# A change to a kernel

A Trainium2 kernel in Tile. Each change is traced through the code before it is run; then its result is given, and at the end why.

## The inputs

From the reference program:

~~~python
D_MODEL = 1024
BATCH = 1
SEQ = 1024
DEPTH = 1
D_MIX = D_MODEL
D_CONV = D_MIX // 2
CONV_GROUPS = 8
D_GLA = D_MIX - D_CONV
GLA_HEADS = 4
HEAD_V = D_GLA // GLA_HEADS
HEAD_K = HEAD_V // 2
D_GLA_K = GLA_HEADS * HEAD_K
GATE_RANK = 16
GATE_NORMALIZER = 16.0
CHUNK = 64
D_FF = 2816
CONV_WIDTH = 3
EPS = 1e-6
SPLIT_SIZES = (D_CONV, D_CONV, D_CONV,
               D_GLA_K, D_GLA_K, D_GLA, D_GLA,
               GATE_RANK, GATE_RANK)
D_IN = sum(SPLIT_SIZES)
kernel_name = "hybrid_shortconv_gla_convffn_encoder"
_drawn_inputs = setup_inputs
def setup_inputs(seed: int = 0) -> dict:
    key = jax.random.key(seed)
    ks = jax.random.split(key, 20)
    f32 = jnp.float32
    nrm = lambda k, shape, scale: jax.random.normal(k, shape, f32) * scale
    gain = lambda k, shape: 1.0 + 0.05 * jax.random.normal(k, shape, f32)
    return {
        "x": jax.random.normal(ks[0], (BATCH, SEQ, D_MODEL), f32),
        "norm_mix_pre": gain(ks[1], (DEPTH, D_MODEL)),
        "norm_mix_post": gain(ks[2], (DEPTH, D_MODEL)),
        "norm_ffn_pre": gain(ks[3], (DEPTH, D_MODEL)),
        "norm_ffn_post": gain(ks[4], (DEPTH, D_MODEL)),
        "w_in": nrm(ks[5], (DEPTH, D_MODEL, D_IN), D_MODEL ** -0.5),
        "conv_a": nrm(ks[6], (DEPTH, CONV_WIDTH, D_CONV), CONV_WIDTH ** -0.5),
        "gate_up_fwd": nrm(ks[7], (DEPTH, GATE_RANK, D_GLA_K), GATE_RANK ** -0.5),
        "gate_bias_fwd": nrm(ks[8], (DEPTH, D_GLA_K), 0.1),
        "gate_up_bwd": nrm(ks[9], (DEPTH, GATE_RANK, D_GLA_K), GATE_RANK ** -0.5),
        "gate_bias_bwd": nrm(ks[10], (DEPTH, D_GLA_K), 0.1),
        "gla_head_norm": gain(ks[11], (DEPTH, HEAD_V)),
        "w_out": nrm(ks[12], (DEPTH, D_MIX, D_MODEL), D_MIX ** -0.5),
        "w_up": nrm(ks[13], (DEPTH, D_MODEL, 2 * D_FF), D_MODEL ** -0.5),
        "conv_ffn": nrm(ks[14], (DEPTH, CONV_WIDTH, 2 * D_FF), CONV_WIDTH ** -0.5),
        "w_down": nrm(ks[15], (DEPTH, D_FF, D_MODEL), D_FF ** -0.5),
    }
def setup_inputs(seed=0):
    import zlib
    import numpy as np
    out = dict(_drawn_inputs(seed))
    spreads = {}
    factors = {'gate_bias_fwd': 4.621, 'gate_bias_bwd': 4.306}
    for name, (base, spread) in spreads.items():
        noise = np.random.default_rng([zlib.crc32(name.encode()), seed]).standard_normal(out[name].shape)
        drawn = base * np.exp(spread * noise) if base else spread * noise
        out[name] = jnp.asarray(drawn.astype(out[name].dtype))
    for name, factor in factors.items():
        out[name] = (out[name] * factor).astype(out[name].dtype)
    return out
~~~

## The kernel

This version passes the check below. Parts that the changes do not touch are left out, as marked.

~~~python
from contextlib import ExitStack
import concourse.bass as bass
import concourse.tile as tile
from concourse import mybir
from concourse.masks import make_identity
from concourse._compat import with_exitstack
F32 = mybir.dt.float32
F32R = mybir.dt.float32r
I32 = mybir.dt.int32
AF = mybir.ActivationFunctionType
ALU = mybir.AluOpType
PSUM = bass.MemoryType.PSUM
DRAM = bass.MemoryType.DRAM
P = 128
D = 1024
L = 1024
KT = D // P
NT = L // P
HALF = 512
HEADS = 4
DK = 64
DV = 128
CH = 64
NC = L // CH
RANK = 16
FF = 2816
NFC = FF // P
EPS = 1e-6
O_GB, O_GC, O_GV, O_Q, O_K, O_V, O_GO, O_LR = 0, 512, 1024, 1536, 1792, 2048, 2560, 3072
VR = 544
VH = VR // 2
NQ = NFC // 2
NG = -(-NFC // 4)
N_IDLE = 26
# ... lines 35 to 55 left out
):
# ... lines 57 to 63 left out
    edge = ctx.enter_context(tc.tile_pool(name="edge", bufs=1, side="right"))
    edge.tile([P, 56], F32, tag="fill", name="fill_r")
    cpool = ctx.enter_context(tc.tile_pool(name="cpool", bufs=1))
    actp = ctx.enter_context(tc.tile_pool(name="actp", bufs=4))
    ypool = ctx.enter_context(tc.tile_pool(name="ypool", bufs=8))
    wpool = ctx.enter_context(tc.tile_pool(name="wpool", bufs=6))
    rawp = ctx.enter_context(tc.tile_pool(name="rawp", bufs=3))
    psp = ctx.enter_context(tc.tile_pool(name="psp", bufs=4, space=PSUM))
    dramp = ctx.enter_context(tc.tile_pool(name="dramp", bufs=8, space=DRAM))
    def ps_tile(name):
        return psp.tile([P, 1024], F32, tag="ps", name=name)
    def act_tile(name):
        return actp.tile([P, KT, HALF], F32R, tag="act", name=name)
    wu_d = dramp.tile([P, 4, 4, HALF], F32, tag="wud", name="wud", bufs=1)
    wu_p = {c: dramp.tile([P, 4, 4, P], F32, tag="wup", name=f"wup{c}", bufs=2) for c in (4, 5)}
    wd_d = [dramp.tile([P, 4, HALF], F32, tag="wdd", name=f"wdd{q}", bufs=NQ) for q in range(NQ)]
    def row_tile(name):
        return ypool.tile([P, D], F32, tag="y", name=name)
    def up_begin(k, tile, after):
        t = [tile(f"wu{k}{x}").rearrange("p (a n) -> p a n", a=2) for x in "gv"]
        for c, w in zip((0, FF), t):
            if after is not None:
                nc.gpsimd.tensor_copy(w[:, 0, 0:1], after)
            load = nc.gpsimd.dma_start(out=w, in_=w_up[:, k::4, c : c + HALF])
        loads.append(load)
        return t
    def block_sums(ag, av):
        nc.gpsimd.tensor_add(av[:, 1], av[:, 0], av[:, 1])
        nc.gpsimd.tensor_sub(av[:, 0], ag[:, 0], av[:, 0])
        nc.gpsimd.tensor_sub(ag[:, 0], av[:, 1], ag[:, 0])
        nc.gpsimd.tensor_sub(ag[:, 1], ag[:, 1], ag[:, 0])
    def up_end(k, ag, av):
        block_sums(ag, av)
        nc.gpsimd.dma_start(out=wu_d[:, 1:3, k, :], in_=av)
        nc.gpsimd.dma_start(out=wu_d[:, 0:4:3, k, :], in_=ag)
    def pair_begin(c, tile, after):
        t = [tile(f"wp{c}{x}") for x in "gv"]
        for o, w in zip((c, NFC + c), t):
            if after is not None:
                nc.gpsimd.tensor_copy(w[:, 0:1], after)
            v = w.rearrange("p (k n) -> p k n", n=P)
            for ks in (slice(0, 4), slice(4, KT)):
                load = nc.gpsimd.dma_start(out=v[:, ks], in_=w_up[:, ks, o * P : (o + 1) * P])
        loads.append(load)
        return [w.rearrange("p (a n) -> p a n", a=2) for w in t]
    def pair_end(c, ag, av):
        block_sums(ag, av)
        nc.gpsimd.dma_start(out=wu_p[c][:, 1:3].rearrange("p a k n -> p a (k n)"), in_=av)
        nc.gpsimd.dma_start(out=wu_p[c][:, 0:4:3].rearrange("p a k n -> p a (k n)"), in_=ag)
    def down_begin(q, tile, after):
        w1, w2 = (tile(f"wd{2 * q + i}r") for i in range(2))
        for i, w in enumerate((w1, w2)):
            if after is not None:
                nc.gpsimd.tensor_copy(w[:, 0:1], after)
            load = nc.gpsimd.dma_start(out=w, in_=w_down[(2 * q + i) * P : (2 * q + i + 1) * P, :])
        loads.append(load)
        return w1, w2
    def down_end(q, w1, w2):
        lo, hi = slice(0, HALF), slice(HALF, D)
        nc.gpsimd.tensor_sub(w1[:, lo], w1[:, hi], w1[:, lo])
        nc.gpsimd.tensor_sub(w1[:, hi], w2[:, hi], w1[:, hi])
        nc.gpsimd.tensor_sub(w2[:, hi], w2[:, hi], w1[:, lo])
        nc.gpsimd.tensor_sub(w2[:, lo], w2[:, lo], w2[:, hi])
        for i, w in enumerate((w1, w2)):
            nc.gpsimd.dma_start(out=wd_d[q][:, 2 * i : 2 * i + 2, :].rearrange("p a t -> p (a t)"), in_=w)
    def border_tile(name):
        return wpool.tile([P, D], F32R, tag="w", name=name).bitcast(F32)
    def late_tile(name):
        return sp.tile([P, D], F32, tag="r", name=name)
# ... lines 133 to 135 left out
    def side(tile=row_tile, after=None, ahead=0):
        if jobs:
            begin, end, i = jobs.pop(0)
            begun.append((end, i, begin(i, tile, after)))
        while len(begun) > ahead:
            end, i, t = begun.pop(0)
            with tc.issue_after(loads[-1].ins) if ahead else ExitStack():
                end(i, *t)
    NPB = 21
    eps = cpool.tile([P, 1], F32, tag="eps", name="eps")
    prm = cpool.tile([P, P + NPB], F32, tag="prm", name="prm")
    ident = cpool.tile([P, P], F32, tag="ident", name="ident")
    make_identity(nc, ident)
    nc.vector.memset(eps, EPS)
    small = ctx.enter_context(tc.tile_pool(name="small", bufs=4))
    small.tile([P, 32], F32, tag="fill", name="fill_l", bufs=1)
    pinned = [False]
    def keep(ins):
        return tc.keep_in_program_order(ins) if pinned[0] else ins
    def rstd_of(ss, width, rest=None):
        n = ss.shape[1]
        v = small.tile([P, n], F32, tag=f"rv{n}", name="rv", bufs=4 if n == 1 else 2)
        a = small.tile([P, n], F32, tag=f"rs{n}", name="rs", bufs=4 if n == 1 else 2)
        t = small.tile([P, n], F32, tag=f"rt{n}", name="rt", bufs=4 if n == 1 else 2)
        bias = eps[:, 0:1] if rest is None else rest
        keep(nc.scalar.activation(a, ss, AF.Ln, bias=bias, scale=1.0 / width))
        keep(nc.vector.tensor_scalar(v, ss, 1.0 / width, bias, op0=ALU.mult, op1=ALU.add))
        keep(nc.scalar.activation(a, a, AF.Exp, scale=-0.5))
        if n == 1:
            keep(nc.vector.scalar_tensor_tensor(t, a, v[:, 0:1], a, op0=ALU.mult, op1=ALU.mult))
        else:
            nc.vector.tensor_mul(t, a, a)
            nc.vector.tensor_mul(t, t, v)
        keep(nc.vector.tensor_scalar(t, t, -0.5, 1.5, op0=ALU.mult, op1=ALU.add))
        keep(nc.vector.tensor_mul(a, a, t))
        return a
    def gain_tile(pool, g, name, bufs):
        t = pool.tile([P, D], F32, tag=name, name=name, bufs=bufs)
        nc.sync.dma_start(out=t, in_=g[0:1, :].broadcast_to([P, D]))
        return t
    def split_weight(raw, shape, name, pool=None, tag="w"):
        pool = pool or wpool
        hi = pool.tile(shape, F32R, tag=tag, name=name + "h")
        lo = pool.tile(shape, F32R, tag=tag, name=name + "l")
        nc.scalar.copy(hi, raw)
        nc.vector.tensor_sub(lo, raw, hi.bitcast(F32))
        return hi, lo
    def load_cols(pieces, name):
        n = sum(w for _, _, w in pieces)
        raw = rawp.tile([P, KT, n], F32, tag="raw", name=name + "r")
        o = 0
        for src, c0, w in pieces:
            nc.sync.dma_start(out=raw[:, :, o : o + w], in_=src[:, :, c0 : c0 + w])
            o += w
        return split_weight(raw, [P, KT, n], name)
    def act_table(name):
        tc.keep_in_program_order(nc.scalar.preload_act_table_set(name))
    def feature_chunk_halves(w, act, name, apart=False):
        wh, wl = w
        ps = ps_tile(name)
# ... lines 196 to 208 left out
    def feature_chunk(w, act, name):
        wh, wl = w
        ps = ps_tile(name)
        o = [ps[:, hf * HALF : (hf + 1) * HALF] for hf in range(2)]
        for k in range(KT):
            for a, wt in ((0, wh), (1, wh), (0, wl)):
                for hf in range(2):
                    nc.tensor.matmul(o[hf], wt[:, k, :], act[hf][a][:, k, :], start=(k == 0 and wt is wh and a == 0),
                                     stop=(k == KT - 1 and wt is wl))
            if between:
                between.pop(0)()
        return ps
# ... lines 221 to 238 left out
    def transpose_split(h, act, t, name, parts=1):
        for _ in transpose_steps(h, act, t, name, parts):
            pass
    hT = [(act_tile(f"hTh{i}"), act_tile(f"hTl{i}")) for i in range(2)]
    mix = ExitStack()
    gp = mix.enter_context(tc.tile_pool(name="gp", bufs=1))
    V = [gp.tile([P, HEADS * DV], F32, tag=f"V{t}", name=f"V{t}") for t in range(NT)]
    lrT = gp.tile([96, L], F32R, tag="lrT", name="lrT")
    up96 = gp.tile([96, HEADS, P], F32R, tag="up96", name="up96")
    gates = ExitStack()
    tp = gates.enter_context(tc.tile_pool(name="tp", bufs=1, side="right"))
    yT = [None] * KT
    def split(hi, lo, src):
        nc.scalar.copy(hi, src)
        nc.vector.tensor_sub(lo, src, hi.bitcast(F32))
    def product(o, a, b, start):
        (ah, al), (bh, bl) = a, b
        for k in range(4):
            for q, (w, m) in enumerate(((ah, bh), (ah, bl), (al, bh))):
                nc.tensor.matmul(o, w[:, k, :], m[:, k, :], start=start and k == 0 and q == 0, stop=k == 3 and q == 2,
                                 skip_group_check=True)
    def bank(name):
        return ps_tile(name)[:, 0:HALF]
    g_sums = [None] * 4
    g_last = [None] * 2
    def gate_sums(i, ps):
        sl = slice(i * P, (i + 1) * P)
        if i % 2 == 0:
            g_last[i // 2] = row_tile(f"gl{i}").rearrange("p (i k t) -> p i k t", i=2, t=P)
        last = g_last[i // 2][:, i % 2]
        g_sums[i] = row_tile(f"gs{i}").rearrange("p (k t) -> p k t", t=P)
        t3, t2 = g_sums[i][:, 0:4], g_sums[i][:, 4:8]
        nc.scalar.copy(last, ps[:, 4:8, :])
        nc.vector.tensor_sub(t3, last, ps[:, 0:4, :])
        nc.vector.tensor_add(t2, t3, hT[0][0][:, 0:4, sl].bitcast(F32))
        nc.vector.tensor_add(t2, t2, hT[0][1][:, 0:4, sl].bitcast(F32))
    def gate_sum_1(i):
        last = g_last[i // 2][:, i % 2]
        nc.vector.tensor_sub(last, last, g_sums[i][:, 4:8])
        return last
    def gate_sum_4(i):
        sl = slice(i * P, (i + 1) * P)
        t4 = g_sums[i][:, 4:8]
        nc.gpsimd.tensor_sub(t4, hT[0][0][:, 4:8, sl].bitcast(F32), t4)
        nc.gpsimd.tensor_add(t4, t4, hT[0][1][:, 4:8, sl].bitcast(F32))
        return t4
    def gate_block(pool, n, src):
        v = pool.tile([P, KT, HALF], F32R, tag="t", name=f"gt{n}").rearrange("p (a k) t -> p a k t", a=2)
        for i in range(4):
            sl = slice(i * P, (i + 1) * P)
            split(v[:, 0, :, sl], v[:, 1, :, sl], src(i))
        return v[:, 0], v[:, 1]
    def gate_load(c):
        raw = rawp.tile([P, KT, P], F32, tag="raw", name=f"go{c}r")
        nc.sync.dma_start(out=raw, in_=w_in[:, :, O_GO + c * P : O_GO + (c + 1) * P])
        return raw
    def gate_operand(raw, shape, name):
        h, l = (wpool.tile(shape, F32R, tag="w", name=f"{name}{x}") for x in "hl")
        split(h, l, raw)
        return h, l
    def gate_weights(p, rg):
        h, l = gate_operand(rg, [P, KT, P], f"go{p}")
        return (h[:, 0:4], l[:, 0:4]), (h[:, 4:8], l[:, 4:8])
    def gate_tiles(p, names):
        return [wpool.tile([P, KT, P], F32R, tag="w", name=f"gs{p}{x}") for x in names]
    def gate_sums_w(rg, rv, w):
        split(w[:, 0], w[:, 1], rv[:, 4:8])
        block_sums(*(r.rearrange("p (a k) n -> p a (k n)", a=2) for r in (rg, rv)))
        return {"a22": (w[:, 0], w[:, 1])}
    def gate_operands(s, rg, rv, tiles):
        for raw, (h, l), names in zip((rg, rv), tiles, (("s2", "s4"), ("s3", "s1"))):
            split(h, l, raw)
            for a, name in enumerate(names):
                s[name] = h[:, 4 * a : 4 * a + 4], l[:, 4 * a : 4 * a + 4]
    act_table("natural_log_exp_and_others")
    with ExitStack() as n1:
        np_ = n1.enter_context(tc.tile_pool(name="np", bufs=2))
        xts = [np_.tile([P, D], F32, tag="x", name=f"x{t}", bufs=4) for t in range(NT)]
        lr96 = np_.tile([P, NT, 96], F32R, tag="lr96", name="lr96", bufs=1)
        def load_x(t):
            nc.sync.dma_start(out=xts[t], in_=x[t * P : (t + 1) * P, :])
        def load_vr(i):
            pool = rawp if i < 3 else np_
            raw = pool.tile([P, 2, VR], F32, tag="raw", name=f"vr{i}r", bufs=3 if i < 3 else 1)
            nc.sync.dma_start(out=raw[:, :, 0:512], in_=w_in[:, 2 * i : 2 * i + 2, O_V : O_V + 512])
            nc.sync.dma_start(out=raw[:, :, 512:VR], in_=w_in[:, 2 * i : 2 * i + 2, O_LR : O_LR + 32])
            return raw
# ... lines 326 to 332 left out
        stk = np_.tile([P, 2, P], F32, tag="stk", name="stk", bufs=1)
# ... lines 334 to 341 left out
        def vr_tiles(i):
            pool = wpool if i < 3 else np_
            return [pool.tile([P, 2, VR], F32R, tag="w", name=f"vr{i}{c}") for c in "hl"]
        vrw = [vr_tiles(i) for i in range(4)]
        def split_hi(i):
            keep(nc.scalar.copy(vrw[i][0], vraw[i]))
        def split_lo(i):
            keep(nc.vector.tensor_sub(vrw[i][1], vraw[i], vrw[i][0].bitcast(F32)))
        def norm_stats(t):
            hs[t] = h = np_.tile([P, D], F32, tag="h", name=f"h{t}")
            ss = small.tile([P, 1], F32, tag="ss", name=f"ss{t}")
            keep(nc.scalar.activation(h, xts[t], AF.Square, accum_out=ss))
            return rstd_of(ss, D)
        def norm_scale(t, rs, parts=1):
            for i in range(parts):
                r = slice(i * D // parts, (i + 1) * D // parts)
                keep(nc.vector.scalar_tensor_tensor(hs[t][:, r], xts[t][:, r], rs[:, 0:1], g1[:, r],
                                                    op0=ALU.mult, op1=ALU.mult))
# ... lines 360 to 378 left out
        def take(it, n):
            for _ in range(n):
                next(it, None)
        pinned[0] = True
        idle = ps_tile("idle")[:, 0:P]
        for _ in range(N_IDLE):
            keep(nc.tensor.transpose(idle, ident, ident))
        rs = norm_stats(0)
        norm_scale(0, rs, 2)
        split_hi(0)
        split_lo(0)
# ... lines 390 to 407 left out
        order = [(k, i) for i in (0, 2, 1) for k in range(KT)]
        for t in range(1, NT):
            pv = proj_v(t, order)
            if t == 1:
                take(pv, 12)
            if t + 2 < NT:
                norm_scale(t + 2, norm_stats(t + 2))
            if t + 1 < NT:
                transpose_split(hs[t + 1], hT, t + 1, f"tx{t + 1}")
            if t + 3 < NT:
                load_x(t + 3)
            take(pv, 25)
            if t == 2:
                pinned[0] = False
            if t == 2:
                side(after=hs[t][:, 0:1])
# ... lines 424 to 428 left out
        t4 = [gate_sum_4(i) for i in range(4)]
        early = ps_tile("pga")
        pa = [early[:, p * HALF : (p + 1) * HALF] for p in range(2)]
        b1 = tuple(x[:, 0:4] for x in hT[0]), tuple(x[:, 4:8] for x in hT[0])
        cv = [row_tile(f"yT{5 + 2 * p}") for p in range(2)]
        for p in range(2):
            product(pa[p], a[p][0], b1[0], True)
        for p in range(2):
            copied = nc.scalar.copy(cv[p][:, 0:HALF], pa[p])
        pp = ps_tile("pprm")
        nc.tensor.transpose(pp[:, 0:P], stk[:, 0, :], ident)
        nc.tensor.transpose(pp[:, P : P + NPB], stk[0:NPB, 1, :], ident[0:NPB, 0:NPB])
        prm_in = nc.vector.tensor_copy(prm, pp[:, 0 : P + NPB])
        pt = ps_tile("plr")
        for t in range(NT):
            nc.tensor.transpose(pt[0:96, t * P : (t + 1) * P], lr96[:, t, :].bitcast(F32), ident)
        nc.vector.tensor_copy(lrT, pt[0:96, :])
        up_raw = np_.tile([32, HEADS, P], F32, tag="upraw", name="upraw", bufs=1)
        nc.gpsimd.memset(up_raw, 0.0)
        nc.sync.dma_start(out=up_raw[0:RANK, :, 0:DK], in_=gate_up_fwd[0].rearrange("r (h d) -> r h d", d=DK))
        nc.sync.dma_start(out=up_raw[RANK : 2 * RANK, :, DK:P], in_=gate_up_bwd[0].rearrange("r (h d) -> r h d", d=DK))
        with tc.issue_after(prm_in.ins):
            nc.vector.tensor_copy(up96[0:32], up_raw)
            nc.vector.tensor_copy(up96[32:64], up_raw)
            nc.vector.tensor_sub(up96[64:96], up_raw, up96[0:32].bitcast(F32))
    tp2 = gates.enter_context(tc.tile_pool(name="tp2", bufs=3, side="right"))
    for p in range(2):
        product(pa[p], a[p][1], b1[1], False)
    with tc.issue_after(copied.ins):
        qk0 = load_cols([(w_in, O_Q, DK), (w_in, O_K, DK)], "qk0")
    ps_qk0 = feature_chunk(qk0, hT, "pqk0")
    w = rawp.tile([P, 2, 4, P], F32R, tag="raw", name="gv0")
# ... lines 461 to 463 left out
    gT[1] = gate_block(tp2, 1, lambda i: t1[i])
    lo, hi = slice(0, HALF), slice(HALF, L)
    cg = [row_tile(f"yT{4 + 2 * p}") for p in range(2)]
    for p in range(2):
        nc.scalar.copy(cg[p][:, lo], pa[p])
    gT[3] = gate_block(tp2, 3, lambda i: g_sums[i][:, 0:4])
    gT[4] = gate_block(tp2, 4, lambda i: t4[i])
    gT[5] = tuple(x[:, 4:8] for x in hT[1])
    for p in range(2):
        w = gs[p]
        pb, pc = bank(f"pgb{p}"), bank(f"pgc{p}")
        product(pb, w["s2"], gT[2], True)
        nc.vector.tensor_add(cg[p][:, hi], cv[p][:, lo], pb)
        product(pc, w["s1"], gT[1], True)
        added = nc.vector.tensor_add(cv[p][:, hi], cv[p][:, lo], pc)
        if p == 0:
            rg, rv = gate_load(2), gate_load(3)
            w1 = wpool.tile([P, 2, 4, P], F32R, tag="w", name="gv1")
            with tc.issue_after(added.ins):
                gs.append(gate_sums_w(rg, rv, w1))
        product(pb, w["s3"], gT[3], False)
        added = nc.vector.tensor_add(cv[p][:, hi], cv[p][:, hi], pb)
        if p == 0:
            tiles = gate_tiles(1, ("2h", "2l")), gate_tiles(1, ("3h", "3l"))
            with tc.issue_after(added.ins):
                gate_operands(gs[1], rg, rv, tiles)
        product(pc, w["s4"], gT[5], False)
        nc.vector.tensor_add(cg[p][:, hi], cg[p][:, hi], pc)
        product(pb, w["a22"], gT[4], False)
        nc.vector.tensor_add(cv[p][:, lo], cv[p][:, lo], pb)
        yT[4 + 2 * p], yT[5 + 2 * p] = cg[p], cv[p]
    gates.close()
    gp = mix.enter_context(tc.tile_pool(name="gp2", bufs=1))
    def ffn_tap(t, r):
        return prm[:, t * 44 + r : t * 44 + r + 1]
    def conv_tap(t, r):
        return prm[:, 132 + t * 4 + r : 132 + t * 4 + r + 1]
    g_head = prm[:, 144:145]
    def gate_bias(h):
        return prm[:, 145 + h : 146 + h]
    mask = gp.tile([P, 2, CH], I32, tag="mask", name="mask")
    rst = gp.tile([P, NC, CH], F32, tag="rst", name="rst")
    rstv = rst.rearrange("p c i -> p (c i)")
    Am = gp.tile([P, 2, HALF], F32, tag="Am", name="Am")
    nc.gpsimd.memset(rst, 1.0)
    nc.gpsimd.memset(rst[0:DK, :, 0:1], 0.0)
    nc.gpsimd.memset(rst[DK:P, :, CH - 1 : CH], 0.0)
    mtmp = Am.rearrange("p a i -> p (a i)")[:, 0 : 2 * CH].rearrange("p (a i) -> p a i", a=2)
    nc.gpsimd.memset(mtmp, 1.0)
    for hf in range(2):
        r = slice(hf * CH, (hf + 1) * CH)
        nc.gpsimd.affine_select(out=mtmp[r, 0, :], in_=mtmp[r, 0, :], pattern=[[1, CH]], base=0,
                                channel_multiplier=-1, compare_op=ALU.is_ge, fill=0.0)
        nc.gpsimd.affine_select(out=mtmp[r, 1, :], in_=mtmp[r, 1, :], pattern=[[-1, CH]], base=0,
                                channel_multiplier=1, compare_op=ALU.is_ge, fill=0.0)
    nc.vector.tensor_copy(mask, mtmp)
    nc.gpsimd.memset(Am, 0.0)
    units = ExitStack()
    mp = units.enter_context(tc.tile_pool(name="mp", bufs=1, side="right"))
    def unit(tag, name, dt=F32, bufs=1):
        return mp.tile([P, L], dt, tag=tag, name=name, bufs=bufs)
    S = mp.tile([P, NC, DV], F32, tag="S", name="S")
    nc.vector.memset(S[0:DK, 0, :], 0.0)
    nc.vector.memset(S[DK:P, NC - 1, :], 0.0)
    last_act = [None]
    left = []
    copied, gated = {}, [None]
    def gla_head(h):
        if h:
            w = load_cols([(w_in, O_Q + h * DK, DK), (w_in, O_K + h * DK, DK)], f"qk{h}")
            ps = feature_chunk(w, hT, f"pqk{h}")
        else:
            ps = ps_qk0
        qd = unit("qd", f"qd{h}", bufs=2)
        kd = unit("kd", f"kd{h}")
        nc.scalar.activation(qd[0:DK], ps[0:DK], AF.Copy, scale=DK ** -0.5)
        nc.scalar.activation(qd[DK:P], ps[0:DK], AF.Copy, scale=DK ** -0.5)
        nc.vector.tensor_copy(kd[0:DK], ps[DK:P])
        nc.scalar.copy(kd[DK:P], ps[DK:P])
        yield
        pg = ps_tile(f"pg{h}")
        for hf in range(2):
            nc.tensor.matmul(pg[:, hf * HALF : (hf + 1) * HALF], up96[:, h, :], lrT[:, hf * HALF : (hf + 1) * HALF],
                             start=True, stop=True)
        m = unit("m", f"m{h}")
        cum = unit("cum", f"cum{h}")
        with tc.issue_after(gated[0].ins) if h == 1 else ExitStack():
            nc.scalar.activation(cum, pg, AF.Abs, bias=gate_bias(h))
        nc.vector.tensor_scalar(m, pg, gate_bias(h), 0.0, op0=ALU.add, op1=ALU.min)
        nc.scalar.activation(cum, cum, AF.Exp, scale=-1.0)
        nc.scalar.activation(cum, cum, AF.Ln, bias=1.0)
        nc.vector.tensor_sub(m, m, cum)
        nc.vector.tensor_tensor_scan(cum[0:DK], rstv[0:DK], m[0:DK], 0.0, op0=ALU.mult, op1=ALU.add)
        nc.vector.tensor_tensor_scan(cum[DK:P, ::-1], rstv[DK:P, ::-1], m[DK:P, ::-1], 0.0, op0=ALU.mult, op1=ALU.add)
        cl = small.tile([P, NC], F32, tag="cl", name=f"cl{h}", bufs=2)
        dec = small.tile([P, NC], F32, tag="dec", name=f"dec{h}", bufs=2)
        cumv = cum.rearrange("p (c i) -> p c i", i=CH)
        nc.vector.tensor_copy(cl[0:DK], cumv[0:DK, :, CH - 1])
        nc.vector.tensor_copy(cl[DK:P], cumv[DK:P, :, 0])
        s = 1.0 / 16.0
        nc.scalar.activation(dec, cl, AF.Exp, scale=s)
        kin = unit("kin", f"kin{h}")
        nc.scalar.activation(m, cum, AF.Exp, scale=s)
        nc.scalar.activation(kin, cum, AF.Exp, scale=-s)
        nc.vector.tensor_sub(cumv, cl.unsqueeze(2).to_broadcast([P, NC, CH]), cumv)
        nc.scalar.activation(cum, cum, AF.Exp, scale=s)
        nc.vector.tensor_mul(qd, qd, m)
        nc.vector.tensor_mul(kin, kin, kd)
        nc.vector.tensor_mul(cum, cum, kd)
        yield
        A = gp.tile([P, HALF], F32, tag="A", name=f"A{h}")
        tiles = {}
        def decayed():
            pk = ps_tile(f"pko{h}")
            for t in range(NT):
                nc.tensor.transpose(pk[:, t * P : (t + 1) * P], cum[:, t * P : (t + 1) * P], ident)
            tiles["koT"] = unit("koT", f"koT{h}")
            copied[h] = nc.scalar.copy(tiles["koT"], pk)
        def scores(i):
            if i == 0:
                tiles["sc"] = ps_tile(f"sc{h}")
            sc = tiles["sc"]
            for c in range(4 * i, 4 * i + 4):
                r = slice((c % 2) * CH, (c % 2 + 1) * CH)
                tk = slice(c * CH, (c + 1) * CH)
                for d in range(2):
                    dr = slice(d * DK, (d + 1) * DK)
                    o0 = d * HALF + (c // 2) * CH
                    nc.tensor.matmul(sc[r, o0 : o0 + CH], kin[dr, tk], qd[dr, tk], start=True, stop=True)
            if i == 3:
                for d in range(2):
                    nc.vector.copy_predicated(
                        Am[:, d, :].rearrange("p (c i) -> p c i", i=CH),
                        mask[:, d : d + 1, :].to_broadcast([P, NC // 2, CH]),
                        sc[:, d * HALF : (d + 1) * HALF].rearrange("p (c i) -> p c i", i=CH))
                nc.vector.tensor_add(A, Am[:, 0, :], Am[:, 1, :])
        def states(i):
            b = i // 2
            if i % 2 == 0:
                tiles["kv"] = ps_tile(f"kv{h}_{b}")
            kv = tiles["kv"]
            for c8 in range(4 * (i % 2), 4 * (i % 2) + 4):
                t = b * 4 + c8 // 2
                par = c8 % 2
                r = slice(par * CH, (par + 1) * CH)
                o0 = par * HALF + (c8 // 2) * DV
                nc.tensor.matmul(kv[:, o0 : o0 + DV], tiles["koT"][r, t * P : (t + 1) * P], V[t][r, h * DV : (h + 1) * DV],
                                 start=True, stop=True)
            if i % 2 == 0:
                return
            kvv = kv.rearrange("p (a i d) -> p a i d", a=2, d=DV)
            for par in range(2):
                lo_c = b * 8 + par
                n = 4 if lo_c + 6 + 1 <= NC - 1 else 3
                nc.scalar.copy(S[0:DK, lo_c + 1 : lo_c + 1 + 2 * n - 1 : 2, :], kvv[0:DK, par, 0:n, :])
                i0 = 1 if lo_c == 0 else 0
                c0 = lo_c + 2 * i0
                n = 4 - i0
                last_act[0] = nc.scalar.copy(S[DK:P, c0 - 1 : c0 - 1 + 2 * n - 1 : 2, :], kvv[DK:P, par, i0:4, :])
            if b == 1:
                scan()
        def step_f(c):
            nc.vector.scalar_tensor_tensor(S[0:DK, c + 1, :], S[0:DK, c, :], dec[0:DK, c : c + 1], S[0:DK, c + 1, :],
                                           op0=ALU.mult, op1=ALU.add)
        def step_b(c):
            nc.vector.scalar_tensor_tensor(S[DK:P, c - 1, :], S[DK:P, c, :], dec[DK:P, c : c + 1], S[DK:P, c - 1, :],
                                           op0=ALU.mult, op1=ALU.add)
        def scan():
            for c in range(1, 8):
                step_f(c)
            for i in range(8, 15):
                step_b(NC + 6 - i)
                step_f(i)
            for c in range(7, 0, -1):
                step_b(c)
        def all_states():
            for step in left:
                step()
            left.clear()
            for i in range(4):
                states(i)
        between.extend((decayed, lambda: None, all_states, lambda: None, lambda: [scores(i) for i in range(4)]))
        yield
        po = ps_tile(f"po{h}")
        for inner in (True, False):
            for c in range(NC) if inner else (c for g in range(0, NC, 4) for c in (g, g + 2, g + 1, g + 3)):
                t, par = divmod(c, 2)
                o0 = par * HALF + t // 2 * DV
                o = po[t % 2 * CH : (t % 2 + 1) * CH, o0 : o0 + DV]
                if inner:
                    r = slice(par * CH, (par + 1) * CH)
                    nc.tensor.matmul(o, A[r, t * CH : (t + 1) * CH], V[t][r, h * DV : (h + 1) * DV],
                                     start=t < 2, stop=False, skip_group_check=True)
                else:
                    nc.tensor.matmul(o, qd[:, c * CH : (c + 1) * CH], S[:, c, :], start=False, stop=True,
                                     skip_group_check=True)
        on = unit("sq", f"on{h}")
        ov = on.rearrange("p (t d) -> p t d", d=DV)
        ss = small.tile([P, NT], F32, tag="ssh", name=f"ssh{h}", bufs=2)
        with tc.high_priority() if h == 0 else ExitStack():
            nc.scalar.activation(on, po, AF.Square)
            nc.vector.reduce_sum(out=ss, in_=ov, axis=mybir.AxisListType.X)
            rs = rstd_of(ss, DV)
            nc.vector.tensor_mul(ov, po.rearrange("p (t d) -> p t d", d=DV), rs.unsqueeze(2).to_broadcast([P, NT, DV]))
        yield
        def outputs():
            pt = ps_tile(f"pot{h}")
            ptv = pt.rearrange("p (a b c i) -> p a b c i", b=2, c=2, i=CH)
            for s in range(NT):
                nc.tensor.transpose(ptv[:, s % 4, :, s // 4, :], on[:, s * P : (s + 1) * P], ident)
            nc.vector.scalar_tensor_tensor(yT[4 + h], pt, g_head, yT[4 + h], op0=ALU.mult, op1=ALU.mult)
        if h + 1 < HEADS:
            left.append(outputs)
        else:
            outputs()
    def conv_tile(j, last):
        w = load_cols([(w_in, O_GC + j * P, P)], f"gc{j}")
        ps = feature_chunk(w, hT, f"pgc{j}")
        c = unit("cc", f"c{j}")
        nc.scalar.copy(c, ps)
        yield
        w = load_cols([(w_in, O_GV + j * P, P)], f"gv{j}")
        ps = feature_chunk(w, hT, f"pgv{j}")
        nc.vector.tensor_mul(c, c, ps)
        u = unit("cu", f"u{j}")
        nc.scalar.activation(u, c, AF.Copy, scale=conv_tap(1, j))
        nc.vector.scalar_tensor_tensor(u[:, 1:L], c[:, 0 : L - 1], conv_tap(0, j), u[:, 1:L], op0=ALU.mult, op1=ALU.add)
        nc.vector.scalar_tensor_tensor(u[:, 0 : L - 1], c[:, 1:L], conv_tap(2, j), u[:, 0 : L - 1],
                                       op0=ALU.mult, op1=ALU.add)
        yield
        w = load_cols([(w_in, O_GB + j * P, P)], f"gb{j}")
        yT[j] = ypool.tile([P, L], F32, tag="y", name=f"yT{j}")
        if last:
            pinned[0] = True
            for i, ps in enumerate(feature_chunk_halves(w, hT, f"pgb{j}", True)):
                if i % 2:
                    r = slice(i // 2 * HALF, (i // 2 + 1) * HALF)
                    nc.vector.tensor_mul(yT[j][:, r], u[:, r], ps[:, r])
            pinned[0] = False
        else:
            nc.vector.tensor_mul(yT[j], u, feature_chunk(w, hT, f"pgb{j}"))
    def conv_steps():
        for j in range(4):
            yield from conv_tile(j, j == 3)
            yield
# ... lines 709 to 711 left out
        side(after=cg[1][:, HALF : HALF + 1], ahead=1)
# ... lines 713 to 740 left out
    w2p = ffn.enter_context(tc.tile_pool(name="w2p", bufs=4))
    def act2_tile(name, shape=(P, KT, HALF)):
        return act2.tile(list(shape), F32R, tag="act2", name=name)
    cvp = ffn.enter_context(tc.tile_pool(name="cvp", bufs=3))
    korder = [4, 5, 6, 7, 0, 1, 2, 3]
    def piece(tag, name):
        if tag in ("w", "r"):
            return (w2p if tag == "w" else cvp).tile([P, D], F32R, tag=tag, name=name)
        return unit(tag, name, F32R, 2 if tag == "qd" else 1)
    homes = [("qd", "kd"), ("m", "cum"), ("kin", "koT"), ("qd", "r"), ("r", "r"), ("S",), ("w", "sq"), ("cc", "cu")]
    wo = {}
    for k, home in zip(korder, homes):
        raw = rawp.tile([P, D], F32, tag="raw", name=f"wo{k}r")
        nc.sync.dma_start(out=raw, in_=w_out[k * P : (k + 1) * P, :])
        if len(home) == 1:
            both = mp.tile([P, 2, D], F32R, tag=home[0], name=f"wo{k}")
            wo[k] = both[:, 0, :], both[:, 1, :]
        else:
            wo[k] = tuple(piece(tag, f"wo{k}{c}") for tag, c in zip(home, "hl"))
        with tc.issue_after(last_act[0].ins):
            split(*wo[k], raw)
    yS = [(act_tile(f"yh{i}"), act_tile(f"yl{i}")) for i in range(2)]
    def split_y(hf):
        for k in korder:
            split(yS[hf][0][:, k, :], yS[hf][1][:, k, :], yT[k][:, hf * HALF : (hf + 1) * HALF])
    x2d = [dramp.tile([P, D], F32, tag="x2d", name=f"x2d{t}") for t in range(NT)]
    ep = ExitStack()
    op = ep.enter_context(tc.tile_pool(name="op", bufs=1))
    gpost = gain_tile(op, norm_mix_post, "gpost", 1)
    g2 = gain_tile(op, norm_ffn_pre, "g2", 1)
    hn = [None] * NT
    normed = [None] * NT
    def behind(t):
        stack = ExitStack()
        for ins in normed[t]:
            stack.enter_context(tc.issue_after(ins.ins))
        return stack
    def w_out_tile(t):
        x2 = row_tile(f"x2_{t}")
        nc.sync.dma_start(out=x2, in_=x[t * P : (t + 1) * P, :])
        ps = ps_tile(f"pw{t}")
        yh, yl = yS[t // 4]
        sl = slice((t % 4) * P, (t % 4 + 1) * P)
        for i, k in enumerate(korder):
            wh, wl = wo[k]
            for q, (a, w) in enumerate(((yh, wh), (yh, wl), (yl, wh))):
                for n in range(2):
                    ins = nc.tensor.matmul(ps[:, n * HALF : (n + 1) * HALF], a[:, k, sl], w[:, n * HALF : (n + 1) * HALF],
                                           start=(i == 0 and q == 0), stop=(i == KT - 1 and q == 2))
                    if t == 0:
# ... lines 791 to 793 left out
        ss = small.tile([P, 1], F32, tag="ss", name=f"ssy{t}")
        nc.scalar.activation(tmp, ps, AF.Square, accum_out=ss)
        rs = rstd_of(ss, D)
        nc.vector.scalar_tensor_tensor(tmp, ps, rs[:, 0:1], gpost, op0=ALU.mult, op1=ALU.mult)
        nc.vector.tensor_add(x2, tmp, x2)
        nc.sync.dma_start(out=x2d[t], in_=x2)
        ss = small.tile([P, 1], F32, tag="ss", name=f"ssx{t}")
        normed_a = nc.scalar.activation(tmp, x2, AF.Square, accum_out=ss)
        rs = rstd_of(ss, D)
        normed[t] = normed_a, nc.vector.scalar_tensor_tensor(tmp, x2, rs[:, 0:1], g2, op0=ALU.mult, op1=ALU.mult)
    b1 = []
    sums = [None] * 4
    b22 = [None] * 2
    def h2_transpose(t):
        ps = ps_tile(f"tx2_{t}").rearrange("p (k t) -> p k t", t=P)
        for k in range(KT):
            nc.tensor.transpose(ps[:, k, :], hn[t][:, k * P : (k + 1) * P], ident)
        i = t % 4
        sl = slice(i * P, (i + 1) * P)
        if t == 0:
            b1.extend((act_tile("b1h"), act_tile("b1l")))
# ... lines 815 to 820 left out
        sums[i] = row_tile(f"sums{i}").rearrange("p (k t) -> p k t", t=P)
# ... lines 822 to 840 left out
    def w_tile(name, shape):
        n_w[0] += 1
        pool = wpool if n_w[0] % 10 < 6 else w2p
        return pool.tile(shape, F32R, tag="w", name=name)
    def spare_tile(name):
        return w_tile(name, [P, D]).bitcast(F32)
    n_raw = [0]
    N_R = 2
    def raw_tile(shape, name, ring=2):
        n_raw[0] += 1
        if ring == 2 and n_raw[0] % 6 >= 3:
            return cvp.tile(shape, F32, tag="r", name=name)
        return rawp.tile(shape, F32, tag="raw", name=name)
    def load(shape, src, name, ring=2):
        raw = raw_tile(shape, name, ring)
        nc.sync.dma_start(out=raw, in_=src)
        return raw
    def load_gate(c, ring=2):
        return load([P, KT, P], w_up[:, :, c * P : (c + 1) * P], f"ug{c}r", ring)
    def split_gate(c, rg):
        h, l = (w_tile(f"ug{c}{x}", [P, KT, P]) for x in "hl")
        split(h, l, rg)
        return (h[:, 0:4], l[:, 0:4]), (h[:, 4:8], l[:, 4:8])
    def split_sums(c, z, name):
        h, l = (w_tile(f"us{c}{name}{x}", [P, 2, 4, P]) for x in "hl")
        split(h, l, z)
        return (h[:, 0], l[:, 0]), (h[:, 1], l[:, 1])
    def split_last(c, rv):
        w = w_tile(f"uv{c}", [P, 2, 4, P])
        split(w[:, 0], w[:, 1], rv)
        return w[:, 0], w[:, 1]
    pair = {}
    N_EARLY, N_DRAM = 4, 6
    def begin_sums(c, ring=2):
        t = pair.setdefault(c, {})
        g = wu_d[:, :, :, c * P : (c + 1) * P] if c < N_EARLY else wu_p[c]
        t["r23"], t["r14"] = (raw_tile([P, 2, 4, P], f"us{c}{i}r", ring) for i in range(2))
        for i, z in enumerate((t["r23"], t["r14"])):
            for a in range(2):
                nc.sync.dma_start(out=z[:, a], in_=g[:, 2 * i + a])
        r = (NFC + c) * P
        t["rv"] = load([P, 4, P], w_up[:, 4:8, r : r + P], f"uv{c}r", ring)
    def sum_tile(c, i, shape, name):
        if c % 2 == 0:
            pool, tag = ((sp, "r"), (sp, "r"), (cvp, "r"), (cvp, "r"))[i]
        else:
            pool, tag = ((rawp, "raw"), (rawp, "raw"), (rawp, "raw"), (cvp, "r"))[i]
        return pool.tile(shape, F32, tag=tag, name=name)
    def make_sums(c):
        t = pair.setdefault(c, {})
        t["rg"], rv = (sum_tile(c, i, [P, KT, P], f"u{x}{c}r") for i, x in enumerate("gv"))
        for w, o in ((t["rg"], c), (rv, NFC + c)):
            nc.sync.dma_start(out=w, in_=w_up[:, :, o * P : (o + 1) * P])
        t["r23"], t["r14"] = (sum_tile(c, 2 + i, [P, 2, 4, P], f"us{c}{i}r") for i in range(2))
        t["rv"] = rv[:, 4:8]
        s2, s3, s1, s4 = t["r23"][:, 0], t["r23"][:, 1], t["r14"][:, 0], t["r14"][:, 1]
        nc.gpsimd.tensor_add(s1, rv[:, 0:4], rv[:, 4:8])
        nc.gpsimd.tensor_sub(s2, s1, t["rg"][:, 0:4])
        nc.gpsimd.tensor_sub(s3, t["rg"][:, 0:4], rv[:, 0:4])
        nc.gpsimd.tensor_sub(s4, t["rg"][:, 4:8], s2)
    def begin(c, t=None):
        pair[c] = {}
        raw = load_gate(c, 0)
        with ExitStack() if t is None else behind(t):
            pair[c]["a11"], pair[c]["a12"] = split_gate(c, raw)
    def first(c, pa=None, cv=None):
        s = pair[c]
        s["pa"] = bank(f"pa{c}") if pa is None else pa
        s["cv"] = row_tile(f"cv{c}") if cv is None else cv
        product(s["pa"], s["a11"], (b1[0][:, 0:4], b1[1][:, 0:4]), True)
    def first_out(c):
        nc.scalar.copy(pair[c]["cv"][:, 0:HALF], pair[c]["pa"])
    def second(c):
        s = pair[c]
        product(s["pa"], s["a12"], (b1[0][:, 4:8], b1[1][:, 4:8]), False)
    def early_cv(c):
        return cvp.tile([P, D], F32, tag="r", name=f"cv{c}")
# ... lines 918 to 929 left out
    act2 = ffn.enter_context(tc.tile_pool(name="act2", bufs=3, side="right"))
    sp = ffn.enter_context(tc.tile_pool(name="sp", bufs=N_R))
    h2_transpose(5)
    early = [ps_tile(f"pa{i}") for i in range(2)]
    def early_bank(c):
        return early[c // 2][:, c % 2 * HALF : (c % 2 + 1) * HALF]
# ... lines 936 to 950 left out
    T = {}
    def block_tile(n, name):
        T[n] = act_tile(name) if n in (1, 2) else act2_tile(name)
        v = T[n].rearrange("p (a k) t -> p a k t", a=2)
        T[n] = (v[:, 0], v[:, 1])
        return T[n]
    def split_block(n, src):
        h, l = block_tile(n, f"t{n}")
        for i in range(4):
            sl = slice(i * P, (i + 1) * P)
            split(h[:, :, sl], l[:, :, sl], src(i))
    def last_block(i):
        return b22[i // 2][:, i % 2]
    def sum_1(i):
        t1, t2 = sums[i][:, 0:4], sums[i][:, 4:8]
        nc.vector.tensor_sub(t1, last_block(i), t2)
        return t1
    def sum_4(i):
        sl = slice(i * P, (i + 1) * P)
        t4 = sums[i][:, 4:8]
        nc.vector.tensor_sub(t4, b1[0][:, 4:8, sl].bitcast(F32), t4)
        nc.vector.tensor_add(t4, t4, b1[1][:, 4:8, sl].bitcast(F32))
        return t4
# ... lines 974 to 979 left out
    act_d = [dramp.tile([P, 7, HALF], F32, tag="actd", name=f"actd{q}", bufs=NQ) for q in range(NQ)]
    odd = {}
    def dwconv(r, src, name):
        u = row_tile(name)
        nc.scalar.activation(u, src, AF.Copy, scale=ffn_tap(1, r))
        nc.vector.scalar_tensor_tensor(u[:, 1:L], src[:, 0 : L - 1], ffn_tap(0, r), u[:, 1:L], op0=ALU.mult, op1=ALU.add)
        nc.vector.scalar_tensor_tensor(u[:, 0 : L - 1], src[:, 1:L], ffn_tap(2, r), u[:, 0 : L - 1],
                                       op0=ALU.mult, op1=ALU.add)
        return u
    def up(c, before=iter(())):
# ... lines 990 to 994 left out
        if N_EARLY <= c + 2 < N_DRAM:
            g = (sp, cvp)[c % 2].tile([P, KT, P], F32, tag="r", name=f"ug{c + 2}r")
# ... lines 997 to 1055 left out
        last_act[0] = nc.scalar.activation(ug, ug, AF.Silu)
# ... lines 1057 to 1082 left out
    gpost2 = rawp.tile([P, D], F32, tag="raw", name="gpost2")
# ... lines 1084 to 1112 left out
    open_tile = [None]
    def passes(o, h, l, t, start, stop, r=slice(0, HALF)):
        sl = slice(t * P, (t + 1) * P)
        for i, (a, b) in enumerate(((h, h), (h, l), (l, h))):
            nc.tensor.matmul(o, a[:, 0, sl], b[:, 1, r], start=start and i == 0, stop=stop and i == 2,
                             skip_group_check=True)
    def big_product(m, banks, start):
        for q in range(NQ):
            h, l = operands(m, q)
            for t in range(4):
                passes(banks[t], h, l, t, start and q == 0, q == NQ - 1)
    def four_banks(name):
        tiles = [ps_tile(f"{name}{i}") for i in range(2)]
        return [tiles[t % 2][:, t // 2 * HALF : (t // 2 + 1) * HALF] for t in range(4)]
    lo, hi = slice(0, HALF), slice(HALF, D)
    y = [row_tile(f"y{t}") for t in range(NT)]
    def evict(rows, half, bank, add=None):
        for t in range(4):
            o = y[rows + t][:, half]
            if add is None:
                nc.scalar.copy(o, bank[t])
            else:
                done = nc.vector.tensor_add(o, y[add[0] + t][:, add[1]], bank[t])
        return done if add else None
# ... lines 1137 to 1158 left out
    def out_tile(t):
        x2 = raw_tile([P, D], f"x2r{t}")
        (nc.gpsimd if t < 4 else nc.sync).dma_start(out=x2, in_=x2d[t])
        o = w_tile(f"o{t}", [P, D]).bitcast(F32)
        yg = w_tile(f"yg{t}", [P, D]).bitcast(F32)
        ss = small.tile([P, 3], F32, tag="ssf", name=f"ssf{t}")
        return x2, o, yg, ss
    def finish(t, x2, yg, o, rs):
        if t == NT - 2:
            nc.scalar.activation(o, yg, AF.Copy, scale=rs[:, 0:1])
            nc.gpsimd.tensor_add(o, o, x2)
            nc.gpsimd.dma_start(out=out[t * P : (t + 1) * P, :], in_=o)
            return
        for r in (lo, hi) if t == NT - 1 else (slice(0, D),):
            nc.vector.scalar_tensor_tensor(o[:, r], yg[:, r], rs[:, 0:1], x2[:, r], op0=ALU.mult, op1=ALU.add)
            (nc.gpsimd if t < 4 else nc.sync).dma_start(out=out[t * P : (t + 1) * P, r], in_=o[:, r])
    for t in range(4):
        x2, o, yg, ss = out_tile(t)
# ... lines 1177 to 1182 left out
        x2, o, yg, ss = out_tile(r4)
# ... lines 1184 to 1207 left out
_INS = ['x', 'norm_mix_pre', 'norm_mix_post', 'norm_ffn_pre', 'norm_ffn_post', 'w_in', 'conv_a',
        'gate_up_fwd', 'gate_bias_fwd', 'gate_up_bwd', 'gate_bias_bwd', 'gla_head_norm',
        'w_out', 'w_up', 'conv_ffn', 'w_down']
_OUTS = [((1, 1024, 1024), 'float32')]
def kernel(**inputs):
# ... lines 1213 to 1219 left out
    for name in _INS:
        a = _np.ascontiguousarray(inputs[name])
        arrays[f"in_{name}_dram"] = a
        args.append(nc.dram_tensor(f"in_{name}_dram", a.shape, _mybir.dt.from_np(a.dtype), kind="ExternalInput").ap())
    for i, (shape, dtype) in enumerate(_OUTS):
        dt = _mybir.dt.from_np(_np.dtype(dtype))
        args.append(nc.dram_tensor(f"out_{i}_dram", shape, dt, kind="ExternalOutput").ap())
# ... lines 1227 to 1232 left out
~~~

## The check

Each version is built for the chip and then run in the instruction-level simulator with its race detector on. The run must end, and the outputs must be finite and agree with the reference within bounds. A version can fail by a data race, a semaphore race, a deadlock, NaN or inf, wrong values, a read of memory that it has not written, or a refusal by the build. The simulator fills memory that was never written with NaN and refuses most reads of bytes that still belong to an earlier tile. Tile gives a tile its slot at its first write; tiles of one tag take their slots in the order in which the code first writes them, while other ready work may be reordered; a deadlock over slots is found when the kernel is built. The race detector takes semaphore waits and drains, with what follows from them, as order. Queue order serves between TensorE's matmuls and transposes, except in the row-tile case below; on another engine it does not order a compute instruction's write after an earlier compute instruction's read, whatever the distance. It also counts as data races, when nothing orders them, two engines on one PSUM bank and 32-partition quadrant, reads included; two matmuls from different row tiles of one tiling mode into one bank and quadrant; and two Pool instructions in which different Q7 cores both read or both write the same 16 partitions, the cores being counted from each operand's start partition. A wait on an engine's compute instruction covers its earlier compute instructions. Most reads of SBUF or PSUM bytes last written under another tensor's name are refused, padding included.

## Change 1, to the kernel above

~~~diff
--- before.py
+++ after.py
@@ -523,9 +523,8 @@
     def unit(tag, name, dt=F32, bufs=1):
         return mp.tile([P, L], dt, tag=tag, name=name, bufs=bufs)
     S = mp.tile([P, NC, DV], F32, tag="S", name="S")
-    nc.vector.memset(S[0:DK, 0, :], 0.0)
-    nc.vector.memset(S[DK:P, NC - 1, :], 0.0)
-    last_act = [None]
+    nc.vector.memset(S[:, 0, :], 0.0)
+    last_act, stepped = [None], [None]
     left = []
     copied, gated = {}, [None]
     def gla_head(h):
@@ -561,7 +560,8 @@
         nc.vector.tensor_copy(cl[0:DK], cumv[0:DK, :, CH - 1])
         nc.vector.tensor_copy(cl[DK:P], cumv[DK:P, :, 0])
         s = 1.0 / 16.0
-        nc.scalar.activation(dec, cl, AF.Exp, scale=s)
+        nc.scalar.activation(dec[0:DK], cl[0:DK], AF.Exp, scale=s)
+        nc.scalar.activation(dec[DK:P], cl[DK:P, ::-1], AF.Exp, scale=s)
         kin = unit("kin", f"kin{h}")
         nc.scalar.activation(m, cum, AF.Exp, scale=s)
         nc.scalar.activation(kin, cum, AF.Exp, scale=-s)
@@ -617,25 +617,14 @@
                 n = 4 if lo_c + 6 + 1 <= NC - 1 else 3
                 nc.scalar.copy(S[0:DK, lo_c + 1 : lo_c + 1 + 2 * n - 1 : 2, :], kvv[0:DK, par, 0:n, :])
                 i0 = 1 if lo_c == 0 else 0
-                c0 = lo_c + 2 * i0
+                c1 = NC - lo_c - 6
                 n = 4 - i0
-                last_act[0] = nc.scalar.copy(S[DK:P, c0 - 1 : c0 - 1 + 2 * n - 1 : 2, :], kvv[DK:P, par, i0:4, :])
+                last_act[0] = nc.scalar.copy(S[DK:P, c1 : c1 + 2 * n - 1 : 2, :],
+                                             kvv[DK:P, par, i0:4, :][:, ::-1, :])
             if b == 1:
-                scan()
-        def step_f(c):
-            nc.vector.scalar_tensor_tensor(S[0:DK, c + 1, :], S[0:DK, c, :], dec[0:DK, c : c + 1], S[0:DK, c + 1, :],
-                                           op0=ALU.mult, op1=ALU.add)
-        def step_b(c):
-            nc.vector.scalar_tensor_tensor(S[DK:P, c - 1, :], S[DK:P, c, :], dec[DK:P, c : c + 1], S[DK:P, c - 1, :],
-                                           op0=ALU.mult, op1=ALU.add)
-        def scan():
-            for c in range(1, 8):
-                step_f(c)
-            for i in range(8, 15):
-                step_b(NC + 6 - i)
-                step_f(i)
-            for c in range(7, 0, -1):
-                step_b(c)
+                for c in range(1, NC - 1):
+                    stepped[0] = nc.vector.scalar_tensor_tensor(S[:, c + 1, :], S[:, c, :], dec[:, c : c + 1],
+                                                                S[:, c + 1, :], op0=ALU.mult, op1=ALU.add)
         def all_states():
             for step in left:
                 step()
@@ -645,18 +634,21 @@
         between.extend((decayed, lambda: None, all_states, lambda: None, lambda: [scores(i) for i in range(4)]))
         yield
         po = ps_tile(f"po{h}")
-        for inner in (True, False):
-            for c in range(NC) if inner else (c for g in range(0, NC, 4) for c in (g, g + 2, g + 1, g + 3)):
-                t, par = divmod(c, 2)
-                o0 = par * HALF + t // 2 * DV
-                o = po[t % 2 * CH : (t % 2 + 1) * CH, o0 : o0 + DV]
-                if inner:
-                    r = slice(par * CH, (par + 1) * CH)
-                    nc.tensor.matmul(o, A[r, t * CH : (t + 1) * CH], V[t][r, h * DV : (h + 1) * DV],
-                                     start=t < 2, stop=False, skip_group_check=True)
-                else:
-                    nc.tensor.matmul(o, qd[:, c * CH : (c + 1) * CH], S[:, c, :], start=False, stop=True,
-                                     skip_group_check=True)
+        def out_of(c):
+            t, par = divmod(c, 2)
+            o0 = par * HALF + t // 2 * DV
+            return po[t % 2 * CH : (t % 2 + 1) * CH, o0 : o0 + DV]
+        for c in range(NC):
+            t, par = divmod(c, 2)
+            r = slice(par * CH, (par + 1) * CH)
+            nc.tensor.matmul(out_of(c), A[r, t * CH : (t + 1) * CH], V[t][r, h * DV : (h + 1) * DV],
+                             start=t < 2, stop=False, skip_group_check=True)
+        for turn in range(2):
+            for c in range(NC):
+                d = c % 2 ^ turn
+                r = slice(d * DK, (d + 1) * DK)
+                nc.tensor.matmul(out_of(c), qd[r, c * CH : (c + 1) * CH], S[r, NC - 1 - c if d else c, :],
+                                 start=False, stop=turn == 1, skip_group_check=True)
         on = unit("sq", f"on{h}")
         ov = on.rearrange("p (t d) -> p t d", d=DV)
         ss = small.tile([P, NT], F32, tag="ssh", name=f"ssh{h}", bufs=2)
~~~

### Trace

1. The hunks, in order.
- Hunk 1: two memsets of `S` become `memset(S[:, 0, :], 0.0)` on 128 partitions; `stepped` is added. The backward state now starts in slot 0.
- Hunk 2: `dec` is written by two ScalarE activations; the second reads `cl[DK:P, ::-1]`.
- Hunk 3: backward copies from `kv` go to slots from `c1 = NC - lo_c - 6` with a reversed PSUM source; `scan` becomes 14 VectorE steps on 128 partitions.
- Hunk 4: the inter-chunk matmuls into `po` (tag `ps`, two banks) go from 16 with K=128 to 32 with K=64, operands at partition 0 or 64, in two turns.

2. Layout of `S`. Backward slot s now holds chunk NC-1-s. The old backward rule was state(c-1) = state(c)·dec[c] + kv[c], with kv[c] placed at old slot c-1. Old slot j becomes new slot 15-j, so kv[c] belongs at slot 16-c. Do the copies put it there? `kvv[.., par, i, :]` is chunk c = b·8 + par + 2i = lo_c + 2i.
- b=0, par=0: lo_c=0, i0=1, n=3, c1=10, slots 10:15:2 = 10, 12, 14. Source reversed: i=3,2,1, chunks 6, 4, 2; 16-c = 10, 12, 14. Match.
- b=0, par=1: c1=9, n=4, slots 9, 11, 13, 15; chunks 7, 5, 3, 1 give 9, 11, 13, 15. Match.
- b=1, par=0: lo_c=8, c1=2, slots 2, 4, 6, 8; chunks 14, 12, 10, 8. Match.
- b=1, par=1: lo_c=9, c1=1, slots 1, 3, 5, 7; chunks 15, 13, 11, 9. Match.
Slots 1 to 15 of partitions 64-127 are all written, slot 0 by the memset. The forward copies fill slots 1 to 15 (lo_c=9 has n=3: 10, 12, 14; lo_c=8: 9, 11, 13, 15). Slot 0 is never overwritten, so it stays zero for heads 1 to 3. No byte of `S` is read unwritten.

3. `dec`. Backward `dec[s]` = exp(cl[15-s]/16). Step c=1: slot 2 = slot 1·dec[1] + slot 2, that is kv[15]·decay of chunk 14 + kv[14], the state seen by chunk 13; the old `step_b(14)` computed exactly this. Step c=7: slot 8 from slot 7 with the decay of chunk 8, plus kv[8]. Step c=14: slot 15 with the decay of chunk 1, plus kv[1]. The forward half equals `step_f(1..14)`. `cl` itself is not reversed, so the broadcast in `tensor_sub(cumv, ...)` is untouched.

4. Legality of the new operands. The reversals sit in free dims, fp32, element-aligned; dim 0 still steps one partition. The step of the `kvv` source is -128 elements, well inside the 16-bit step field and inside one bank (par·512 plus at most 512 columns). Whether ScalarE accepts a negative step, the Trainium skill does not say; this stays open as a small chance of refusal. The scan step has both tensor inputs and the pointer scalar starting at partition 0, so the start-partition comparison is met. Each step reads the slot the previous one wrote; Tile tracks that read-after-write on `S` and places a wait. The removed steps took only their own tile dependencies with them.

5. Placement in `po`. Chunk c: t = c//2, par = c%2; bank = par; partitions (t%2)·64 to +64; columns (t//2)·128. So c=0: bank 0, quadrants 0-1; c=1: bank 1, quadrants 0-1; c=2: bank 0, quadrants 2-3; c=3: bank 1, quadrants 2-3; c=4: bank 0, quadrants 0-1, columns 128-255.

6. Written-bits. `start=t < 2` is set for c=0 to 3, one per bank × partition half, clearing the bits there. Chunks 4 to 15 use disjoint columns and overwrite. All 32 later matmuls have `start=False` and add. Each chunk gets d=0 in one turn and d=1 in the other: `S[0:64, c]` and `S[64:128, 15-c]`, the right states by step 2. The sums are right if the writes are ordered.

7. Row tiles. The Trainium skill, "TensorE: Matmul & The Clock Gate", takes the row position from the start partition of the operands. Every matmul into `po` is now K=64, M=64, one tiling mode.
- Inner loop: `r = par·CH`, so even c uses row tile 0 into bank 0, odd c row tile 64 into bank 1.
- turn 0: `c % 2 ^ turn` parses as (c%2)^turn, so d = par: row tile 0 into bank 0, row tile 64 into bank 1. This agrees with the inner loop; queue order serves.
- turn 1: d = par^1. c=0: `qd[64:128, 0:64]`, `S[64:128, 15]`, row tile 64 into bank 0, quadrants 0-1. c=1: row tile 0 into bank 1, quadrants 0-1. c=15: row tile 0 into bank 1, quadrants 2-3.
The last earlier writer of bank 0, quadrants 0-1, is turn 0, c=12 (t=6, partitions 0-63, columns 384-511), from row tile 0; turn 0, c=0 wrote the very same bytes from row tile 0. Two row tiles therefore write one bank and quadrant.

8. Does anything order turn 1 after turn 0? The Trainium skill, "PSUM — Partial Sum Buffer", states that different row tiles may not access one bank together, that software has to synchronise them, and that such writes raise a collision or give wrong sums. Tile gives two TensorE instructions queue order only, and the check excludes queue order across row tiles. An order needs an explicit drain, or a wait from which the completion of the turn-0 matmuls into that bank follows. Turn 1, c=0 waits at most on `qd` and on `S` slot 15, written by scan step c=14. That step depends on the ScalarE copies from `kv`, which follow the `kv` matmuls, all earlier than any `po` matmul. No VectorE or ScalarE instruction reads `po` between the turns; the first reader is `activation(on, po, AF.Square)`, after turn 1. `stepped[0]` is assigned and appears in no printed line that uses it, and no drain or semaphore wait lies between the turns. `skip_group_check=True` concerns the accumulation group and is no wait. The three matmuls in between (c=13, 14, 15) are distance, not order. The old loop used K=128 for these products, a different tiling mode with no second row tile, so the pair is new.

9. Remaining places. No pool, tag or shape changes, so slots and space are as before. The later reuse of tag `S` by `wo` waits on the release of the tile, which covers the new readers. `last_act[0]` is still a ScalarE copy.

10. Weighing. Indices, decays, zero states and accumulation bits all close. One open point is a refusal of the negative ScalarE steps, possible but unsupported by any stated rule. The pair of step 7 and 8 exists on every schedule: turn 0 from row tile 0 and turn 1, c=0 from row tile 64, both into bank 0, quadrants 0-1 of `po0`, with only queue order between them. The forecast is a data race reported at head 0, at the first matmul of turn 1.

Verdict before the run: it fails with a data race (chance of passing: 8 in 100).

### Result

The version failed with a data race.

~~~text
PsumBankConflict: PSUM bank conflict (core 0): PE WRITE(po0_1696) and the earlier PE WRITE(po0_1696) both use PSUM bank 6, partitions 0-31, and nothing orders them: the earlier instruction is PE instruction #981 and engine PE is only synchronized with PE instructions through #884. PSUM collision: two Tensor Engine matmuls from different row tiles (stationary operands at SBUF partitions 0 and 64, tiling mode 64x64) write the same PSUM bank quadrant (partitions 0-63 and 0-63) without ordering. The PE array runs different row tiles of one tiling mode concurrently; on trn2 this is NRT error 1004 (PSUM_COLLISION) at 4 or more fp32 columns per matmul and silently wrong sums at 1-2 columns.
Prior Instruction I-1725 :  PE Matmult out=[dt.float32@po0_1696_set+384:[[1024, 64], [1, 128]]] in=[dt.float32@S_1261_set+1536:[[2048, 64], [1, 128]], dt.float32@qd0_1293_set+768:[[1024, 64], [1, 64]]] start_tensor_calc=False stop_tensor_calc=False tile_size=(64, 64) tile_position=(0, 0) 
Current Instruction I-1729 :  PE Matmult wait:S[DVE_49]>=171 out=[dt.float32@po0_1696_set:[[1024, 64], [1, 128]]] in=[dt.float32@S_1261_set+132992:[[2048, 64], [1, 128]], dt.float32@qd0_1293_set+65536:[[1024, 64], [1, 64]]] start_tensor_calc=False stop_tensor_calc=True tile_size=(64, 64) tile_position=(64, 0) 
~~~

## Trying a fix

Steps 7 and 8 found this: I-1725 is turn 0, c=12 (`po0` offset 384, tile_position (0, 0)); I-1729 is turn 1, c=0 (offset 0, tile_position (64, 0)). PE #981 lies beyond the synchronized #884. A wait through VectorE between turns must cover both banks.

~~~diff
--- before.py
+++ after.py
@@ -644,13 +644,15 @@
             nc.tensor.matmul(out_of(c), A[r, t * CH : (t + 1) * CH], V[t][r, h * DV : (h + 1) * DV],
                              start=t < 2, stop=False, skip_group_check=True)
+        ss = small.tile([P, NT], F32, tag="ssh", name=f"ssh{h}", bufs=2)
         for turn in range(2):
+            if turn:
+                nc.vector.tensor_copy(ss, po.rearrange("p (n d) -> p n d", d=DV)[:, :, 0])
             for c in range(NC):
                 d = c % 2 ^ turn
                 r = slice(d * DK, (d + 1) * DK)
                 nc.tensor.matmul(out_of(c), qd[r, c * CH : (c + 1) * CH], S[r, NC - 1 - c if d else c, :],
-                                 start=False, stop=turn == 1, skip_group_check=True)
+                                 start=False, stop=True, skip_group_check=True)
         on = unit("sq", f"on{h}")
         ov = on.rearrange("p (t d) -> p t d", d=DV)
-        ss = small.tile([P, NT], F32, tag="ssh", name=f"ssh{h}", bufs=2)
         with tc.high_priority() if h == 0 else ExitStack():
             nc.scalar.activation(on, po, AF.Square)
~~~

The copy reads one column of each of the eight 128-column blocks on 128 partitions, so it waits for every turn-0 output, and every turn-1 matmul overwrites bytes it read and must wait for it. `ss` is rewritten by `reduce_sum`, so no space is added. Sums stay, since `start=False` remains and every block is already written. The remaining risks are an altered schedule and a fault in later heads that the first report hid; both look small. Chance of passing: 88 in 100.

The patched version passed the check.

The pass confirms that a `VectorE` read of `po` between the turns supplies the missing order; the patched version was not run on a chip. It cures the fault but gives up overlap: no turn-1 matmul can start before the copy, which waits for both banks. No run tested `stop=True` alone.

## Why change 1 failed

The Trainium skill, "PSUM — Partial Sum Buffer", leaves it to software to order different row tiles that write one bank and quadrant, disjoint columns included. Before the change each `qd`/`S` product was one K=128 matmul over both directions, with no second row tile of its mode. The `A`/`V` matmuls are safe among themselves and against turn 0, because their row tile and bank both follow `par`; against turn 1 they are not.

The trace in hindsight. The row-tile step (7) and the ordering step (8) decided it, and both hold; step 10 forecast the right place, the first matmul of turn 1 at head 0.

The doubt of step 4 is settled for the build and simulator: the negative ScalarE steps were accepted, and the patched version keeps them; on a chip, not run. The pass also bears out the slots of step 2, the decays of step 3 and the sums of step 6.

To carry over. When matmuls take operands that start in different row tiles, as the K=64 halves of a split K=128 matmul do at partitions 0 and 64, list for each PSUM bank and quadrant which row tiles write it. Two row tiles of one tiling mode that would write one bank and quadrant need separate banks or quadrants, or a wait or an explicit drain between them, since TensorE queue order does not serve.
